# A change to a kernel

A Trainium2 kernel in raw Bass. Each change is traced through the code before it is run; then its result is given, and at the end why.

## The inputs

From the reference program:

~~~python
D_MODEL = 1024
BATCH = 1
SEQ = 512
DEPTH = 1
CHUNK = 64
Q_BLOCK = 128
MEM_TOKENS = 256
D_MIX = D_MODEL
RWKV_HEAD = 64
RWKV_WIDTH = D_MIX // 2
RWKV_HEADS = RWKV_WIDTH // RWKV_HEAD
DECAY_LORA = 64
AAA_LORA = 64
GATE_LORA = 128
RWKV_COLS = 3 * RWKV_WIDTH + DECAY_LORA + AAA_LORA + GATE_LORA
GN_EPS = 64e-5
DIFF_WIDTH = D_MIX - RWKV_WIDTH
DIFF_HEADS = 4
DIFF_VDIM = DIFF_WIDTH // DIFF_HEADS
DIFF_QKDIM = DIFF_VDIM // 2
DIFF_COLS = 3 * DIFF_WIDTH
D_IN_TOTAL = RWKV_COLS + DIFF_COLS
MEM_HEADS = 4
MEM_HEAD_DIM = D_MODEL // MEM_HEADS
D_FF = 4 * D_MODEL
RMS_EPS = 1e-5
NEG_INF = -1e30
DEPTH_2 = 2
HEAD_DIM = 128
EPS = 1e-6
N_HEADS_A = 4
A_WIDTH = N_HEADS_A * HEAD_DIM
IDX_HEADS = 8
IDX_DIM = 64
IDX_TOPK_MAX = 256
N_HEADS_B = 4
GLA_DK = 64
GLA_DV = 128
GLA_GATE_RANK = 16
GLA_TAU = 16.0
B_WIDTH = N_HEADS_B * GLA_DV
N_HEADS_C = 8
C_WIDTH = N_HEADS_C * HEAD_DIM
SB_QBLOCK = 128
ROPE_THETA = 500000.0
ROPE_FRACTION = 4
D_FF_2 = 4 * D_MODEL
def setup_inputs(seed=0):
    out = dict(first_inputs(seed))
    for name, value in second_inputs(seed + 1).items():
        if name != "x":
            out[name + "_2"] = value
    return out
def setup_inputs(seed=0):
    import zlib
    import numpy as np
    out = dict(_drawn_inputs(seed))
    spreads = {}
    factors = {'a0': 2.705,
     'k_k': 2.719,
     'lnx_b': 4.222,
     'norm_mem_w': 6.081,
     'norm_src_w': 4.614,
     'gq_a_2': 8.0,
     'gk_a_2': 8.0,
     'g_gla_2': 6.909,
     'gq_c_2': 8.0,
     'gk_c_2': 8.0}
    for name, (base, spread) in spreads.items():
        noise = np.random.default_rng([zlib.crc32(name.encode()), seed]).standard_normal(out[name].shape)
        drawn = base * np.exp(spread * noise) if base else spread * noise
        out[name] = __import__('jax').numpy.asarray(drawn.astype(out[name].dtype))
    for name, factor in factors.items():
        out[name] = (out[name] * factor).astype(out[name].dtype)
    return out
~~~

## The kernel

This version passes the check below. Parts that the changes do not touch are left out, as marked.

~~~python
from contextlib import ExitStack
import math
import numpy as np
import concourse.bass as bass
from concourse import mybir
F32 = mybir.dt.float32
F32R = mybir.dt.float32r
ACT = mybir.ActivationFunctionType
ALU = mybir.AluOpType
AX = mybir.AxisListType
LN_EXP = "natural_log_exp_and_others"
P = 128
# ... lines 13 to 70 left out
    row, col = i[:, None], i[None, :]
# ... lines 72 to 117 left out
        self.sems, self.own, self.n, self.latest = sems, own, {}, None
    def inc(self, name=None):
        name = name or self.own
        self.n[name] = self.n.get(name, 0) + 1
        self.latest = (self.sems[name], self.n[name])
        return self.sems[name], 1
def build(nc, x_d, mem_d, w_d, c_d, v_d, out_d):
    ctx = ExitStack()
    with ctx:
        def sb(name, shape):
            return ctx.enter_context(nc.sbuf_tensor(name, shape, F32))
        PART = 16
        def sb_both(name, shape):
            offset = nc.sbuf_base
            t = sb(name, shape)
            return t, [nc.alloc_sbuf_tensor_at(f"{name}_r{a}", [P, min(PART, shape[1] - a), S], F32R, offset=offset + a * S * 4)
                       for a in range(0, shape[1], PART)]
        H = sb("H", [P, KT, S])
        HN, (HNR,) = sb_both("HN", [P, KT, S])
        W = sb("W", [P, RING, KT * P])
        WH = ctx.enter_context(nc.sbuf_tensor("WH", [P, 2, KT * P], F32R))
        WL = ctx.enter_context(nc.sbuf_tensor("WL", [P, 2, KT * P], F32R))
        NA = 64
        AR, AR_PARTS = sb_both("AR", [P, NA, S])
        C = sb("C", [P, N_CONST])
        V = sb("V", [P, N_VEC])
        SM = sb("SM", [P, 192])
        PB = [ctx.enter_context(nc.psum_tensor(f"PB{i}", [P, S], F32)) for i in range(8)]
        names = ["w_used", "w_round", "w_split", "x_hi", "x_lo", "vt_ev", "vt_tr", "hid_sq", "hid_hi", "half_h", "act_step",
                 "dve_step", "stage", "mem_in", "c_in", "c_rest", "v_in", "stored", "norm_h", "norm_sq", "norm_acc", "norm_ms",
                 "norm_rs", "norm_out", "sq_used", "fin_sq", "fin_used", "fin_rs1", "fin_ms2", "fin_rs2", "rs_ab", "rs_tok", "rs_tok_ev",
                 "ev_act", "ev_dve", "c_ev", "lora_in", "kk_sq", "bonus_in", "prep_mm", "prep_act", "prep_dve", "sig_ready",
                 "kkln_in", "kk_rs", "cs_ready", "exp_ready", "exp_used", "lam_in", "lam_mm", "lam_exp", "sc_mm", "sc_max",
                 "sc_exp", "prob", "tr_mm", "tr_ev", "pv_mm", "o_ev", "on_sq", "on_mm", "on_rs", "on_out", "ch_in", "ch_tr",
                 "ch_trev", "tu_mm", "tu_in", "aq_mm", "aq_ev", "bq_mm", "bq_ev", "l_in", "lv_x", "lv_xev", "lv_tu", "lv_tev",
                 "lv_uev", "p1_mm", "p1_ev", "ta_mm", "ta_ev", "w1_mm", "w1_ev", "g_ev", "sa_mm",
                 "sa_ev", "gu_mm", "y_mm", "y_ev", "gn_mm", "gn_c", "gn_sq", "gn_ln", "gn_rs", "mix_out", "relu", "mlp_a",
                 "rope_mm", "rope_ev", "iw_tr", "iw_ev", "gate_mm", "gate_in", "gate_ln", "gb_ready", "idx_mm", "idx_r",
                 "idx_acc", "a_sq", "a_mm", "a_rs", "a_sc", "lv_d", "lv_e", "lv_in", "lvl_mm", "lvl_ev", "g_eb", "g_ed",
                 "gla_out", "g_ede", "ke_in", "ke_tr", "ke_ev", "kv2_mm", "sh_ev", "go_mm", "go_sq", "go_nm", "go_ln", "go_rs",
                 "go_ev", "c_sq", "c_nm", "c_rs", "c_sc", "c_rln", "c_abs", "c_exp", "c_l", "c_nl", "c_la", "c_prob"]
        sems = {n: ctx.enter_context(nc.semaphore(n)) for n in names}
        x_in = [ctx.enter_context(nc.semaphore(f"x_in{i}")) for i in range(KT // 2)]
        slot_loaded = [ctx.enter_context(nc.semaphore(f"slot_loaded{i}")) for i in range(RING)]
        def cst(name, a=0, b=None):
            o, n = CO[name]
            return C[:, o + a:o + (n if b is None else b)]
        def vec(name, a=0, b=None):
            o, n = VO[name]
            return V[:, o + a:o + (n if b is None else b)]
        def sc(name):
            return cst("scalars", SC[name], SC[name] + 1)
        flat = AR[:, :, :].rearrange("p a n -> p (a n)")
        PW = S + 1
        PX = flat[:, 0:14 * PW].rearrange("p (m n) -> p m n", n=PW)
        LORA, GD, K0, R0, V0 = 0, 1, 2, 6, 10
        SIG, CS, AG, KK, BON, GT = (AR[:, a:a + 4, :] for a in (15, 19, 23, 27, 31, 35))
        TMP = AR[:, 39:41, :]
        DQ, DK, DV = (AR[:, a:a + 4, :] for a in (41, 45, 49))
        SQ, ACC, LN, RS = AR[:, 48:56, :], AR[:, 56, :], AR[:, 57, :], AR[:, 58, :]
# ... lines 178 to 189 left out
            s0 += len(STEPS[a])
            e0 += len(STEPS[a]) * MAPS[a]
        PIPE = 3
        N_MIX, N_SRC, N_MEM, N_MLP, N_FINAL, N_FFN0, N_MIX1, N_FFN1 = range(8)
        RES = {N_MEM: 0, N_MLP: 8, N_FINAL: 16, N_FFN0: 24, N_MIX1: 32, N_FFN1: 40, None: 48}
        RSN = (N_MLP, N_FFN0, N_FFN1)
        RS_DONE = {N_MIX: 1, N_SRC: 2, N_MEM: 3, N_MLP: 4, N_FFN0: 5, N_MIX1: 6, N_FFN1: 7}
        SQ_USE = {N_MLP: 0, N_FFN0: 1, N_MIX1: 2, N_FFN1: 3}
        LAMP, LAME, NLAM, SUBW, KA1 = SM[:, 0:2], SM[:, 2:4], SM[:, 4:5], SM[:, 5:6], SM[:, 6:10]
        ECH = SM[:, 16:48].rearrange("p (a c) -> p a c", c=8)
        def nmax(i, m=0, n=1):
            return SM[:, 48 + 2 * (i % 4) + m:48 + 2 * (i % 4) + m + n]
        def psum_of(i, m=0, n=1):
            return SM[:, 56 + 2 * (i % 4) + m:56 + 2 * (i % 4) + m + n]
        def recip(i, m=0, n=1):
            return SM[:, 64 + 2 * (i % 4) + m:64 + 2 * (i % 4) + m + n]
        def tile(t):
            return slice(t * P, (t + 1) * P)
        def pk(a, n=1, w=None):
            return AR[:, a:a + n, :].rearrange("p a (h n) -> p (a h) n", n=w)
        AQ_, BQ_, TU_, X_, L_ = ((41, 43), (45, 47), (49, 21), 51, (52, 53))
# ... lines 211 to 218 stand in the diff
        MT, MN = mview[:, 0:8, :], mview[:, 8:16, :]
        MK = AR[:, 8:12, :].rearrange("p a (b m) -> p (a b) m", m=MEM)
        MV = AR[:, 19:23, :].rearrange("p (t a) n -> p t (a n)", t=2)
        MNH = arr(40, 44).rearrange("p a (b m) -> p (a b) m", m=MEM)
        MNL = arr(4, 8).rearrange("p a (b m) -> p (a b) m", m=MEM)
        MQ, MO = AR[:, 48:56, :], AR[:, 40:48, :]
        MPR, MPT = AR[:, 32:34, :], AR[:, 34:36, :]
        SPLITS = {"mix": [53, 54, 55, 56, 57, 59, 60, 58], "src": None, "out": range(24, 32), "mem": range(24, 32),
                  "mo": range(0, 8), "mlp0": range(48, 56), "ab": [34, 56, 57, 58, 59, 60, 61, 62],
                  "oab": range(18, 26), "mlp1": range(40, 48), "c": range(48, 56), "oc": range(8, 16),
                  "mlp2": range(40, 48)}
        ORDER = {"oab": (4, 5, 6, 7, 0, 1, 2, 3)}
        def k_order(x):
            return ORDER.get(x, range(KT))
        SPLIT_NO = {name: n for n, name in enumerate(SPLITS)}
        def x_full(x, k):
            return MN[:, k, :] if x == "src" else MO[:, k, :] if x == "mo" else CQ[:, k, :] if x == "oc" else HN[:, k, :]
        def x_hi(x, k):
            return MNH[:, k, :] if x == "src" else arr(SPLITS[x][k], SPLITS[x][k] + 1)[:, 0, :]
        def x_lo(x, k):
            plane = 40 + k if x == "mo" else k if x == "oc" else 48 + k if x == "mlp1" else None
            return MNL[:, k, :] if x == "src" else HNR[:, k, :] if plane is None else arr(plane, plane + 1)[:, 0, :]
# ... lines 241 to 264 left out
        EVD = {i: n + 1 for n, i in enumerate([*range(5, 18), *range(26, 30)])}
# ... lines 266 to 296 left out
        def _(pool):
            pool.wait_ge(sems["c_in"], 16)
            for u in range(STREAM_UNITS):
# ... lines 300 to 305 left out
                pool.tensor_tensor(WL[:, u % 2, :], w, WH[:, u % 2, :].bitcast(F32), ALU.subtract)\
                    .then_inc(sems["w_split"], 1)
        @block.scalar
        def _(act):
# ... lines 310 to 392 left out
            def tr_evac(name, j, n, bank=0):
# ... lines 394 to 397 left out
                f(PT_of(name)[:, j % 2, 0:n * P], PB[bank][:, 0:n * P], ACT.Copy).then_inc(*A.inc("tr_ev"))
# ... lines 399 to 428 left out
            def tokens_ev(t, n, bank):
                act.wait_ge(sems["ch_tr"], 4 * t + n + 1)
                f((TOKA, TOKV, TOKB, TOKK)[n][t % 2], PB[bank][:, :].rearrange("p (a n) -> p a n", n=P), ACT.Copy)\
                    .then_inc(*A.inc("ch_trev"))
            def level_ev(t, l):
# ... lines 434 to 436 left out
                f(AR[:, TU_[t % 2] + 1, :], PB[2][:, :], ACT.Copy).then_inc(*A.inc("lv_uev"))
# ... lines 438 to 444 left out
            for t in range(TT):
# ... lines 446 to 456 left out
                act.wait_ge(sems["p1_mm"], t + 1)
                f(P1, PB[6][:, :].rearrange("p (a n) -> p a n", n=P), ACT.Copy).then_inc(*A.inc("p1_ev"))
                level_ev(t, 4)
                act.wait_ge(sems["ta_mm"], t + 1)
                for c in range(2):
                    f(TA[:, 4 * c:4 * c + 4, :], PB[4 + c][:, 0:256].rearrange("p (a n) -> p a n", n=64), ACT.Copy)\
                        .then_inc(*A.inc("ta_ev"))
                act.wait_ge(sems["w1_mm"], t + 1)
                f(W1, PB[2][:, :].rearrange("p (a n) -> p a n", n=P), ACT.Copy, scale=-1.0).then_inc(*A.inc("w1_ev"))
# ... lines 466 to 561 left out
            def scaled_tokens(dst, bank):
                for t in range(TT):
                    ins = f(dst[:, tile(t)], PB[bank][:, tile(t)], ACT.Copy, scale=RSTOK[:, t:t + 1])
                ins.then_inc(*A.inc("ev_act"))
            def head_rstd(j, bank, out, done, nm, nr):
# ... lines 567 to 569 left out
                f(out, PB[bank][:, :], ACT.Ln, scale=1.0 / P, bias=sc("eps2")).then_inc(*A.inc())
# ... lines 571 to 676 left out
            for r in C_ROUNDS:
# ... lines 678 to 708 left out
                if r % 2 == 0 and hd < 8:
                    for c, x in enumerate((CQ, CK)):
# ... lines 711 to 734 left out
        def _(dve):
# ... lines 736 to 741 left out
            def tt(out, a, b, op):
                return dve.tensor_tensor(out, a, b, op)
# ... lines 744 to 749 left out
            def add_squares(n, k, w=S):
                dve.wait_ge(sems["norm_sq"], n * KT + k + 1)
                if k:
                    dve.wait_ge(*D.latest)
                    tt(ACC[:, 0:w], SQ[:, 0, 0:w] if k == 1 else ACC[:, 0:w], SQ[:, k, 0:w], ALU.add)\
                        .then_inc(*D.inc("norm_acc" if k == KT - 1 else None))
            def rest(x, k, n=None):
                dve.wait_ge(sems["x_hi"], SPLIT_NO[x] * KT + (k if n is None else n) + 1)
                tt(x_lo(x, k), x_full(x, k), x_hi(x, k).bitcast(F32), ALU.subtract).then_inc(*D.inc("x_lo"))
# ... lines 759 to 766 left out
            def residual(n, unit, bank, per=1):
                for k in range(KT):
                    dve.wait_ge(sems["w_used"], UNIT[unit] + per * (k + 1))
                    tt(H[:, k, :], H[:, k, :], PB[bank(k)][:, :], ALU.add).then_inc(*D.inc("norm_h"))
# ... lines 771 to 775 left out
            def split_residual(n, unit, bank, x, w, sq, acc, per=1):
                base = SPLIT_NO[x] * KT
                for k in range(KT + 1):
                    if k < KT:
                        dve.wait_ge(sems["w_used"], UNIT[unit] + per * (k + 1))
                        tt(H[:, k, :], H[:, k, :], PB[bank(k)][:, :], ALU.add).then_inc(*D.inc("norm_h"))
                    if k:
                        dve.wait_ge(sems["x_hi"], base + k)
                        stt(x_lo(x, k - 1), H[:, k - 1, :], w(k - 1), x_hi(x, k - 1).bitcast(F32), ALU.mult, ALU.subtract)\
                            .then_inc(*D.inc("x_lo"))
                    if k >= 2:
# ... lines 787 to 789 left out
                        tt(acc, acc, sq[:, (k - 1) % 2, :], ALU.add).then_inc(*D.inc("norm_acc" if k == KT else "sq_used"))
            def hidden(n, half):
# ... lines 792 to 795 left out
                for j in range(17):
# ... lines 797 to 801 left out
                    if j:
                        dve.wait_ge(sems["hid_hi"], done + j)
                        tt(MAL[:, j - 1, :], RL[:, (j - 1) % 2, :], MAH[:, j - 1, :].bitcast(F32), ALU.subtract)\
                            .then_inc(*D.inc("mlp_a"))
            def mlp(n):
                hidden(n, 0)
                for k in range(KT):
                    dve.wait_ge(sems["w_used"], UNIT[f"down{n}a"] + 2 * (k + 1))
                    tt(H[:, k, :], H[:, k, :], PB[6 + k % 2][:, :], ALU.add).then_inc(*D.inc("half_h"))
# ... lines 811 to 817 left out
            ts(KA1, vec("k_a"), -1.0, 1.0, ALU.mult, ALU.add).then_inc(*D.inc())
# ... lines 819 to 825 left out
            tt(NLAM, LAME[:, 1:2], LAME[:, 0:1], ALU.subtract).then_inc(*D.inc())
            dve.wait_ge(*D.latest)
            ts(NLAM, NLAM, 0.2, None, ALU.subtract).then_inc(*D.inc())
            def shift(m, name=None):
                dve.wait_ge(sems["ev_act"], m + 1)
                cur = PX[:, m, 1:PW]
                tt(TMP[:, m % 2, :], PX[:, m, 0:S], cur, ALU.subtract).then_inc(*D.inc())
                dve.wait_ge(*D.latest)
                stt(cur, TMP[:, m % 2, :], vec("mu", m, m + 1), cur, ALU.mult, ALU.add).then_inc(*D.inc(name))
# ... lines 835 to 844 left out
            for m in range(R0, 14):
                shift(m)
            for p in range(4):
                dve.wait_ge(sems["prep_act"], 4 + p + 1)
                ts(TMP[:, p % 2, :], AG[:, p, :], vec("k_a", p, p + 1), KA1[:, p:p + 1], ALU.mult, ALU.add).then_inc(*D.inc())
# ... lines 850 to 852 left out
                stt(BON[:, p, :], PX[:, R0 + p, 1:PW], vec("r_k", p, p + 1), PX[:, K0 + p, 1:PW], ALU.mult, ALU.mult)\
# ... lines 854 to 863 left out
            for p in range(4):
                dve.tensor_tensor_scan(CS[:, p, :], cst("reset64"), SIG[:, p, :], 0.0, ALU.mult, ALU.add).then_inc(*D.inc())
                dve.wait_ge(*D.latest)
                tt(SIG[:, p, :], CS[:, p, :], SIG[:, p, :], ALU.subtract).then_inc(*D.inc("cs_ready"))
# ... lines 868 to 870 left out
            for p in range(4):
# ... lines 872 to 875 left out
                tt(PX[:, R0 + p, 1:PW], PX[:, R0 + p, 1:PW], CS[:, p, :], ALU.mult).then_inc(*D.inc())
            dve.tensor_copy(ECH, CS[:, :, 63::64]).then_inc(*D.inc())
            dve.wait_ge(*D.latest)
            steps = STEPS["diff"]
            for i in range(len(steps) + PIPE + 2):
                if i < len(steps):
# ... lines 882 to 884 left out
                    for pb in banks:
                        tt(pb[:, w - 64:w], pb[:, w - 64:w], cst("chunk_bias"), ALU.add).then_inc(*D.inc())
                    dve.wait_ge(*D.latest)
                    for m, pb in enumerate(banks):
                        rd(nmax(i, m), pb[:, 0:w], ALU.max, negate=True).then_inc(*D.inc("sc_max" if m else None))
                j = i - 1
                if 0 <= j < len(steps):
                    w = (steps[j][1] + 1) * P
                    dve.wait_ge(sems["sc_exp"], 2 * (j + 1))
                    dve.reciprocal(recip(j, 0, 2), psum_of(j, 0, 2)).then_inc(*D.inc())
                    dve.wait_ge(*D.latest)
                    tt(recip(j, 1), recip(j, 1), NLAM, ALU.mult).then_inc(*D.inc())
                    dve.wait_ge(*D.latest)
                    ts(PR2[:, j % 2, 0:w], PR2[:, j % 2, 0:w], recip(j, 1), None, ALU.mult).then_inc(*D.inc())
                    dve.wait_ge(*D.latest)
                    stt(PR1[:, j % 2, 0:w], PR1[:, j % 2, 0:w], recip(j, 0), PR2[:, j % 2, 0:w], ALU.mult, ALU.add)\
                        .then_inc(*D.inc("prob"))
                j = i - PIPE - 1
                if 0 <= j < len(steps) and steps[j][1] == TT - 1:
                    h = steps[j][0]
                    dve.wait_ge(sems["on_rs"], h + 1)
                    stt(HN[:, 4 + h, :], PB[2 + h % 2][:, :], SUBW, OLN, ALU.mult, ALU.mult).then_inc(*D.inc("on_out"))
            end_stage()
# ... lines 908 to 915 stand in the diff
                o = CO[name][0]
                return C[:, o:o + P].rearrange("p (k n) -> p k n", k=2).unsqueeze(2).to_broadcast([P, 2, 4, 64])
            eye8 = cst("eye64").unsqueeze(1).to_broadcast([P, 8, 64])
            eye24 = cst("eye64").unsqueeze(1).unsqueeze(1).to_broadcast([P, 2, 4, 64])
            def decays(t):
                ech = ECH[:, :, 2 * t:2 * t + 2].unsqueeze(3).to_broadcast([P, 4, 2, 64])
                for src, dst in ((AG[:, :, tile(t)], BP), (PX[:, K0:K0 + 4, 1 + t * P:1 + (t + 1) * P], KP)):
                    tt(dst.rearrange("p a (c n) -> p a c n", n=64), src.rearrange("p a (c n) -> p a c n", n=64), ech, ALU.mult)\
                        .then_inc(*D.inc("ch_in"))
            def masked(t, name, plane, banks, mask):
                dve.wait_ge(sems[name + "_mm"], t + 1)
                for q in range(2):
                    tt(quads(AR[:, plane + q, :], 2), quads(PB[banks[q]][:, :], 2), pair_mask(mask), ALU.mult)\
                        .then_inc(*D.inc(name + "_ev"))
            def first_inverse(t):
                dve.wait_ge(sems["tu_mm"], t + 1)
                dst = [AR[:, TU_[t % 2]:TU_[t % 2] + 2, 256 * q:256 * q + 256].rearrange("p k (e n) -> p k e n", n=64) for q in range(2)]
                for q in range(2):
                    tt(dst[q], quads(PB[5 + q][:, :], 2), pair_mask("m_low0"), ALU.mult).then_inc(*D.inc())
                dve.wait_ge(*D.latest)
                for q in range(2):
                    tt(dst[q], eye24, dst[q], ALU.subtract).then_inc(*D.inc("tu_in"))
            def lower(t, l):
                dve.wait_ge(sems["aq_ev"], 2 * t + 2)
                m = cst("m_up", 64 * l, 64 * l + 64).unsqueeze(1).unsqueeze(1).to_broadcast([P, 2, 4, 64])
                tt(quads(AR[:, L_[l % 2], :], 2), AR[:, AQ_[t % 2]:AQ_[t % 2] + 2, 0:256].rearrange("p k (e n) -> p k e n", n=64), m,
                   ALU.mult).then_inc(*D.inc("l_in"))
            def correction(t, l):
                dve.wait_ge(sems["lv_x"], 5 * t + l + 1)
# ... lines 945 to 962 stand in the diff
            fade(0)
            decays(0)
            first_inverse(0)
            masked(0, "aq", AQ_[0], (3, 7), "m_strict")
            lower(0, 0)
            masked(0, "bq", BQ_[0], (1, 6), "m_strict")
            for t in range(TT):
                correction(t, 0)
                if t:
                    innovation(2 * t - 2)
                lower(t, 1)
                if t < 3:
                    first_inverse(t + 1)
                correction(t, 1)
                if t:
                    next_state(2 * t - 2)
                lower(t, 2)
                if t:
                    innovation(2 * t - 1)
                correction(t, 2)
                lower(t, 3)
# ... lines 984 to 990 left out
                if t < 3:
                    masked(t + 1, "aq", AQ_[(t + 1) % 2], (3, 7), "m_strict")
                    lower(t + 1, 0)
                    masked(t + 1, "bq", BQ_[(t + 1) % 2], (1, 6), "m_strict")
# ... lines 995 to 997 left out
            for p in range(4):
                dve.wait_ge(sems["gn_mm"], p + 1)
                stt(HN[:, p, :], PB[p][:, :], -1.0 / 64, HN[:, p, :], ALU.mult, ALU.add).then_inc(*D.inc("gn_c"))
# ... lines 1001 to 1008 left out
            for p in range(4):
                stt(HN[:, p, :], HN[:, p, :], vec("lnx_b", p, p + 1), BON[:, p, :], ALU.add, ALU.add).then_inc(*D.inc())
# ... lines 1011 to 1037 left out
            for k in range(KT + 1):
                if k < KT:
                    dve.wait_ge(sems["w_used"], UNIT["down0b"] + 2 * (k + 1))
                    tt(H[:, k, :], H[:, k, :], PB[6 + k % 2][:, :], ALU.add).then_inc(*D.inc("norm_h"))
                if k:
                    dve.wait_ge(sems["x_hi"], base + k)
                    stt(x_lo("ab", k - 1), H[:, k - 1, :], GFM[:, k - 1:k], x_hi("ab", k - 1).bitcast(F32), ALU.mult, ALU.subtract)\
                        .then_inc(*D.inc("x_lo"))
                if k >= 2:
# ... lines 1047 to 1049 left out
                    tt(ACC1, ACC1, FSQ1[:, (k - 1) % 2, :], ALU.add).then_inc(*D.inc())
                    tt(ACC2, ACC2, FSQ2[:, (k - 1) % 2, :], ALU.add).then_inc(*D.inc("norm_acc" if k == KT else "fin_used"))
# ... lines 1052 to 1063 left out
            def rope(j):
# ... lines 1065 to 1070 left out
                tt(x, x, T1, ALU.add).then_inc(*D.inc("rope_ev"))
# ... lines 1072 to 1090 left out
            for p in range(2):
                dve.wait_ge(sems["gate_mm"], p + 1)
                ts(GE[0][:, p, :], PB[4 + p][:, :], vec("b_gate", p, p + 1), None, ALU.add).then_inc(*D.inc("gate_in"))
            dve.wait_ge(sems["gate_ln"], 1)
            stt(GB, GE[0], 0.0, GE[1], ALU.min, ALU.subtract).then_inc(*D.inc())
            dve.wait_ge(*D.latest)
            for p in range(2):
                dve.tensor_tensor_scan(GE[0][:, p, :], cst("reset128"), GB[:, p, :], 0.0, ALU.mult, ALU.add).then_inc(*D.inc())
            dve.wait_ge(*D.latest)
            dve.tensor_copy(GB, GE[0]).then_inc(*D.inc("gb_ready"))
            def rel(l, dst):
                s = LEVELS[l]
                g = GB.rearrange("p a (g n) -> p (a g) n", n=2 * s)
                tt(dst.rearrange("p a (g n) -> p (a g) n", n=2 * s), g, g[:, :, s - 1:s].to_broadcast([P, 1024 // (2 * s), 2 * s]),
                   ALU.subtract).then_inc(*D.inc("lv_d"))
# ... lines 1106 to 1108 left out
            for n, (t, h) in enumerate(INDEX_STEPS):
# ... lines 1110 to 1115 left out
                else:
                    dve.wait_ge(*D.latest)
                    stt(SCORE[:, t, 0:w], RLU[:, n % 2, 0:w], IW[:, t, h:h + 1], SCORE[:, t, 0:w], ALU.mult, ALU.add)\
                        .then_inc(*D.inc("idx_acc"))
            dve.wait_ge(*D.latest)
            for t in range(1, TT):
                w = (t + 1) * P
                tt(SCORE[:, t, w - 64:w], SCORE[:, t, w - 64:w], cst("chunk_bias"), ALU.add).then_inc(*D.inc())
            dve.wait_ge(sems["idx_mm"], 24)
            b3 = GB.rearrange("p a (t n) -> p (a t) n", n=P)
            tt(GED.rearrange("p a (t n) -> p (a t) n", n=P), b3[:, :, P - 1:P].to_broadcast([P, 8, P]), b3, ALU.subtract)\
# ... lines 1127 to 1141 left out
            def topk_end(t):
# ... lines 1143 to 1148 left out
                dve.tensor_reduce(NGT, s, AX.X, ALU.add).then_inc(*D.inc())
                dve.tensor_tensor_scan(WORK[:, 0:w], cst("ones", 0, 1).to_broadcast([P, w]), EQ[:, 0:w], 0.0, ALU.mult, ALU.add)\
                    .then_inc(*D.inc())
                dve.wait_ge(*D.latest)
                ts(NGT, NGT, -1.0, 128.0, ALU.mult, ALU.add).then_inc(*D.inc())
# ... lines 1154 to 1156 left out
                tt(s, s, EQ[:, 0:w], ALU.add).then_inc(*D.inc())
                dve.wait_ge(*D.latest)
                ts(s, s, -1.0, -NEG, ALU.add, ALU.mult).then_inc(*D.inc())
            rounds = [(t, n) for t in range(1, TT) for n in range(16)]
            for i in range(11, 27):
                if 12 <= i < 18:
                    evict(i)
                if i in LEVEL_AT:
                    l = LEVEL_AT[i]
                    mask = cst("gla_mask", 7 * P, 8 * P) if l == 0 else cst("gla_mask", (l - 1) * P, l * P)
                    for n in range(4):
                        dve.wait_ge(sems["lvl_mm"], 4 * l + n + 1)
                        dst, src = (x.rearrange("p (a n) -> p a n", n=P) for x in (ATT[:, n, :], PB[4 + n][:, :]))
                        if l == 0:
                            tt(dst, src, mask.unsqueeze(1).to_broadcast([P, 4, P]), ALU.mult).then_inc(*D.inc("lvl_ev"))
                        else:
                            dve.copy_predicated(dst, mask.bitcast(mybir.dt.uint32).unsqueeze(1).to_broadcast([P, 4, P]), src)\
# ... lines 1174 to 1194 left out
            for t in range(3):
                dve.wait_ge(sems["kv2_mm"], max(t + 1, 2))
                bank, o = (6, 256 * t) if t < 2 else (7, 0)
                dve.wait_ge(sems["g_eb"], 1)
                if t == 0:
                    dve.tensor_copy(GSH[:, 1, :], PB[bank][:, o:o + 256]).then_inc(*D.inc("sh_ev"))
                else:
                    dve.wait_ge(*D.latest)
                    for p in range(2):
                        e = t * P + P - 1
                        stt(GSH[:, t + 1, p * P:(p + 1) * P], GSH[:, t, p * P:(p + 1) * P], GEB[:, p, e:e + 1],
                            PB[bank][:, o + p * P:o + (p + 1) * P], ALU.mult, ALU.add)\
# ... lines 1207 to 1216 left out
            for i in range(len(steps) + 1):
                if i < len(steps):
# ... lines 1219 to 1222 left out
                    if t == 0:
                        tt(pb[:, 64:P], pb[:, 64:P], cst("chunk_bias"), ALU.add).then_inc(*D.inc())
                    else:
                        tt(pb[:, 0:w], pb[:, 0:w], SCORE[:, t, 0:w], ALU.add).then_inc(*D.inc())
# ... lines 1227 to 1252 left out
            def stick(i):
# ... lines 1254 to 1260 left out
                stt(la, z[:, 0:w], 0.0, nl, ALU.max, ALU.add).then_inc(*D.inc("c_nl"))
# ... lines 1262 to 1264 left out
                dve.tensor_tensor_scan(rc[:, ::-1], cst("ones", 0, 1).to_broadcast([P, w]), la[:, ::-1], 0.0, ALU.mult, ALU.add)\
                    .then_inc(*D.inc())
                dve.wait_ge(*D.latest)
                tt(la, z[:, 0:w], rc, ALU.subtract).then_inc(*D.inc())
                dve.wait_ge(*D.latest)
                tt(la[:, w - P:w], la[:, w - P:w], cst("strict_bias"), ALU.add).then_inc(*D.inc("c_la"))
# ... lines 1271 to 1286 left out
            for k in range(KT):
                dve.wait_ge(sems["w_used"], UNIT["down2b"] + 2 * (k + 1))
                tt(H[:, k, :], H[:, k, :], PB[6 + k % 2][:, :], ALU.add).then_inc(*D.inc("norm_h"))
        @block.tensor
        def _(pe):
# ... lines 1292 to 1301 left out
            def take(b):
                if free[b] is not None:
                    pe.wait_ge(sems[free[b][0]], free[b][1])
                    free[b] = None
            def mm(out, lhsT, rhs, start=True, stop=True, **k):
                return pe.matmul(out, lhsT, rhs, start=start, stop=stop, **k)
# ... lines 1308 to 1357 left out
            def to_tokens(bank, src, n, ev, tiles=TT):
                pe.wait_ge(sems["vt_ev"], n + 1)
                take(bank)
                for t in range(tiles):
                    last = tr(PB[bank][:, tile(t)], src(t))
                last.then_inc(*T.inc("vt_tr"))
                free[bank] = ("ev_act", ev)
            def norm_sum(n, width=S):
                pe.wait_ge(sems["norm_acc"], n + 1)
                take(4)
                if n == N_FINAL:
                    take(5)
                    mm(PB[4][:, :], cst("ones"), ACC1)
                    mm(PB[5][:, :], cst("ones"), ACC2).then_inc(*T.inc("norm_ms"))
                    free[4], free[5] = ("fin_rs1", 1), ("fin_ms2", 1)
                    return
                mm(PB[4][:, 0:width], cst("ones"), ACC[:, 0:width]).then_inc(*T.inc("norm_ms"))
                free[4] = ("norm_rs", RS_DONE[n])
            def first_unit(bank, x, u, norm=None):
                take(bank)
                pe.wait_ge(sems["w_split"], u + 1)
                for wi, xi in ((0, 0), (1, 0), (0, 1)):
                    for n, k in enumerate(k_order(x)):
                        if wi == 0:
                            pe.wait_ge(sems[("x_hi", "x_lo")[xi]], SPLIT_NO[x] * KT + n + 1)
                        ins = pe.matmul(PB[bank][:, :], (WH, WL)[wi][:, u % 2, tile(k)], (x_hi, x_lo)[xi](x, k),
# ... lines 1384 to 1387 left out
            def token_scale():
                take(4)
                for t in range(TT):
                    last = mm(PB[4][:, t:t + 1], (RSAB if unit[0] < UNIT["c_in"] else RS)[:, tile(t)], cst("ident", 0, 1))
# ... lines 1392 to 1395 left out
            mm(PB[7][:, 0:2], cst("ones"), LAMP).then_inc(*T.inc("lam_mm"))
            free[7] = ("lam_exp", 1)
            norm_sum(N_MIX)
            def prep(n, lhsT, rhs, w=S):
                b = 4 + n % 4
                take(b)
                mm(PB[b][:, :], lhsT, rhs).then_inc(*T.inc("prep_mm"))
# ... lines 1403 to 1426 left out
            for i in range(len(steps) + PIPE + 1):
                j = i - PIPE - 1
                if 0 <= j < len(steps) and steps[j][1] == TT - 1:
# ... lines 1430 to 1432 left out
                    mm(PB[1][:, :], cst("ones"), OSQ).then_inc(*T.inc("on_mm"))
                    free[1] = ("on_rs", h + 1)
                if i < len(steps):
# ... lines 1436 to 1439 left out
                    for m in range(2):
                        b = 4 + 2 * (i % 2) + m
                        take(b)
                        r = slice(64 * m, 64 * m + 64)
                        last = mm(PB[b][:, 0:w], DQ[r, h, tile(t)], DK[r, h, 0:w])
# ... lines 1445 to 1457 left out
                if 0 <= j < len(steps):
# ... lines 1459 to 1463 left out
                    for k in range(t + 1):
                        last = mm(PB[b][:, tile(t)], DV[:, h, tile(k)], PT[:, j % 2, tile(k)], start=k == 0, stop=k == t)
# ... lines 1466 to 1471 left out
            def px(m, t, lo=0, n=P):
                return PX[:, m, 1 + t * P + lo:1 + t * P + lo + n]
            def tokens(t, n, bank):
                if n >= 2:
                    pe.wait_ge(sems["ch_in"], 2 * t + n - 1)
                take(bank)
                for p in range(4):
                    src = (alpha(p, t), px(V0 + p, t), BP[:, p, :], KP[:, p, :])[n]
                    last = tr(PB[bank][:, tile(p)], src)
                last.then_inc(*T.inc("ch_tr"))
                free[bank] = ("ch_trev", 4 * t + n + 1)
            def chunk_products(t, name, banks, ev, *kinds):
                take(banks[0])
                take(banks[1])
                for e in range(4):
                    for k, (lhs, rhs, swap) in enumerate(kinds):
                        for c in range(2):
                            half = 1 - c if swap else c
                            for q in range(2):
                                r, o = slice(64 * q, 64 * q + 64), 256 * k + 64 * e
                                last = mm(PB[banks[q]][64 * half:64 * half + 64, o:o + 64], lhs(e, t)[r, 64 * c:64 * c + 64],
# ... lines 1493 to 1495 left out
            key, query = (lambda p, t: px(K0 + p, t)), (lambda p, t: px(R0 + p, t))
# ... lines 1497 to 1502 left out
            def corner(t, l):
# ... lines 1504 to 1506 left out
                for n in range(8):
                    for c in range(2):
                        last = mm(PB[0][64 * c:64 * c + 64, 64 * n:64 * n + 64], sub(L_[l % 2], 1 - c, n), sub(TU_[t % 2], 1 - c, n))
                last.then_inc(*T.inc("lv_x"))
                free[0] = ("lv_xev", 5 * t + l + 1)
            def widen(t, l):
                pe.wait_ge(sems["lv_xev"], 5 * t + l + 1)
                if l:
                    pe.wait_ge(sems["lv_uev"], 5 * t + l)
# ... lines 1516 to 1518 left out
                for n in range(8):
                    if l < 4:
                        for c in range(2):
                            mm(PB[1][64 - 64 * c:128 - 64 * c, 64 * n:64 * n + 64], sub(u, c, n), sub(X_, c, n))
                    for c in range(2):
                        last = mm(PB[2][64 * c:64 * c + 64, 64 * n:64 * n + 64], sub(X_, c, n), sub(u, c, n))
# ... lines 1525 to 1527 left out
                free[2] = ("lv_uev", 5 * t + l + 1)
            def value_terms(t):
# ... lines 1530 to 1532 left out
                for e in range(4):
                    for q in range(2):
                        for c in range(2):
                            r, v = slice(64 * c, 64 * c + 64), slice(64 * q, 64 * q + 64)
                            o = P * e + 64 * q
                            last = mm(PB[6][r, o:o + 64], sub(BQ_[t % 2] + q, c, e), TOKV[t % 2][r, e, v])
                last.then_inc(*T.inc("p1_mm"))
                free[6] = ("p1_ev", t + 1)
            def solved_alpha(t):
                pe.wait_ge(sems["lv_uev"], 5 * t + 5)
                pe.wait_ge(sems["ch_trev"], 4 * t + 1)
                take(4)
                take(5)
                for e in range(4):
                    for c in range(2):
                        for q in range(2):
                            r, v = slice(64 * c, 64 * c + 64), slice(64 * q, 64 * q + 64)
                            last = mm(PB[4 + c][v, 64 * e:64 * e + 64], TOKA[t % 2][r, e, v], sub(TU_[t % 2] + 1, c, 4 * q + e))
                last.then_inc(*T.inc("ta_mm"))
                free[4], free[5] = ("ta_ev", 2 * t + 1), ("ta_ev", 2 * t + 2)
            def solved_values(t):
                pe.wait_ge(sems["p1_ev"], t + 1)
                take(2)
                for e in range(4):
                    for q in range(2):
                        for c in range(2):
                            r, v = slice(64 * c, 64 * c + 64), slice(64 * q, 64 * q + 64)
                            o = P * e + 64 * q
                            last = mm(PB[2][r, o:o + 64], sub(TU_[t % 2] + 1, c, 4 * q + e), P1[r, e, v])
                last.then_inc(*T.inc("w1_mm"))
                free[2] = ("w1_ev", t + 1)
            def state_read(c):
                t, r = c // 2, slice(64 * (c % 2), 64 * (c % 2) + 64)
                pe.wait_ge(sems["ta_ev"], 2 * t + 2)
# ... lines 1567 to 1604 stand in the diff
            for n in range(4):
                tokens(0, n, (7, 3, 7, 5)[n])
            a_products(0)
            b_products(0)
            for t in range(TT):
                corner(t, 0)
                if t:
                    state_read(2 * t - 2)
                widen(t, 0)
                if t < 3:
                    first_products(t + 1)
                corner(t, 1)
                if t:
                    state_add(2 * t - 2)
                widen(t, 1)
# ... lines 1620 to 1625 stand in the diff
                if t:
# ... lines 1627 to 1634 stand in the diff
                    tokens(t + 1, 2, 7)
                corner(t, 4)
                if t < 3:
                    tokens(t + 1, 3, 5)
                value_terms(t)
                widen(t, 4)
                if t < 3:
                    a_products(t + 1)
                solved_alpha(t)
                if t < 3:
                    b_products(t + 1)
# ... lines 1646 to 1654 stand in the diff
            for p in range(4):
                mm(PB[p][:, :], cst("bd_ones"), HN[:, p, :]).then_inc(*T.inc("gn_mm"))
                free[p] = ("gn_c", p + 1)
            for p in range(4):
                pe.wait_ge(sems["gn_sq"], p + 1)
                take(4 + p)
                mm(PB[4 + p][:, :], cst("bd_ones"), SIG[:, p, :]).then_inc(*T.inc("gn_mm"))
                free[4 + p] = ("gn_ln", p + 1)
            take(4)
            norm_sum(N_SRC, MEM)
            evb = 26
            project(8, 0, "ev_act", "src", width=MEM, evbase=evb)
            project(8, 0, "norm_h", "out", evbase=RES[N_MEM])
            for m in range(9):
                if m < 8:
                    project(1, m, "vt_ev", "src", first=False, width=MEM, evbase=VT["mem"] + m)
                if m == 0:
                    take(4)
                    norm_sum(N_MEM)
                if m:
                    to_tokens(5 + (m - 1) % 2, lambda t: MV[:, t, tile(m - 1)], VT["mem"] + m - 1, evb + 8 + m, 2)
            project(2, 6, "ev_act", "mem", evbase=evb + 16, banks=8)
            steps = STEPS["mem"]
            b0 = BASE["mem"]
            for i in range(len(steps) + PIPE):
                if i < len(steps):
# ... lines 1681 to 1684 left out
                    for j in range(2):
                        last = mm(PB[b][:, 0:MEM], MQ[:, 2 * h + j, tile(t)], MK[:, 2 * h + j, :], start=j == 0, stop=j == 1)
# ... lines 1687 to 1699 left out
                if j >= 0:
# ... lines 1701 to 1704 left out
                    for d in range(2):
                        for k in range(2):
                            last = mm(PB[b][:, tile(d)], MV[:, k, h * MEM + d * P:h * MEM + (d + 1) * P], MPT[:, j % 2, tile(k)],
# ... lines 1708 to 1762 left out
            def rope_mm(j):
# ... lines 1764 to 1768 left out
                mm(PB[3][:, :], cst("rope_i" if j < 5 else "rope_a"), rope_plane(j)).then_inc(*T.inc("rope_mm"))
                free[3] = ("rope_ev", j + 1)
            for i in range(30):
# ... lines 1772 to 1782 left out
                if i == 7:
# ... lines 1784 to 1789 left out
                    for p in range(2):
                        take(4 + p)
                        mm(PB[4 + p][:, :], vec("gate_up", p * P, (p + 1) * P)[0:16], MISC[0:16, :]).then_inc(*T.inc("gate_mm"))
                        free[4 + p] = ("gate_in", p + 1)
                if 8 <= i < 12:
                    for n in range(6 * (i - 8), 6 * (i - 8) + 6):
# ... lines 1796 to 1799 left out
                        r = slice(64 * (h % 2), 64 * (h % 2) + 64)
                        take(b)
                        mm(PB[b][:, 0:(t + 1) * P], IQ[r, h // 2, tile(t)], IK[r, 0:(t + 1) * P]).then_inc(*T.inc("idx_mm"))
                        free[b] = ("idx_r", n + 1)
                if 11 <= i < 19:
# ... lines 1805 to 1807 left out
                    mm(PB[2][:, :], cst("ones"), SQA[:, j % 2, :]).then_inc(*T.inc("a_mm"))
                    free[2] = ("a_rs", j + 1)
                if i in LEVEL_AT:
# ... lines 1811 to 1815 left out
                    for n in range(4):
                        q, th = n // 2, n % 2
                        r = slice(64 * q, 64 * q + 64)
                        take(4 + n)
                        for e in range(4):
                            t, p = 2 * th + e // 2, e % 2
                            k_, q_ = (GK, GQ) if l == 0 else (GKE, GQE)
                            last = mm(PB[4 + n][:, tile(e)], k_[r, p, tile(t)], q_[r, p, tile(t)])
# ... lines 1824 to 1841 left out
                if i == 27:
                    pe.wait_ge(sems["ev_act"], EV3)
                    for t in range(3):
# ... lines 1845 to 1847 left out
                        for h in range(4):
                            r = slice(64 * (h % 2), 64 * (h % 2) + 64)
                            o = (256 * t if t < 2 else 0) + P * (h // 2)
                            last = mm(PB[6 + t // 2][r, o:o + P], GKT[:, t, h * 64:h * 64 + 64], GV[:, h, tile(t)])
# ... lines 1852 to 1854 left out
                if i == 28:
                    for h in range(4):
                        take(4 + h)
                        for t in range(TT):
                            th, e = t // 2, 2 * (t % 2) + h // 2
                            mm(PB[4 + h][:, tile(t)], GV[:, h, tile(t)], ATT[:, 2 * (h % 2) + th, tile(e)],
                               start=t == 0, stop=t == 0, skip_group_check=True)
                    pe.wait_ge(sems["sh_ev"], 3)
                    for h in range(4):
                        r = slice(64 * (h % 2), 64 * (h % 2) + 64)
                        for t in range(1, TT):
                            last = mm(PB[4 + h][:, tile(t)], GSH[r, t, P * (h // 2):P * (h // 2) + P], GQE[r, h // 2, tile(t)],
                                      start=False, stop=True, skip_group_check=True)
# ... lines 1868 to 1870 left out
            for h in range(4):
                pe.wait_ge(sems["go_sq"], h + 1)
                take(2 + h % 2)
                mm(PB[2 + h % 2][:, :], cst("ones"), GSQ[:, h, :]).then_inc(*T.inc("go_nm"))
# ... lines 1875 to 1878 left out
            for i in range(len(steps) + PIPE):
                if i < len(steps):
# ... lines 1881 to 1884 left out
                    mm(PB[b][:, 0:w], QA[:, h, tile(t)], KA[:, h, 0:w]).then_inc(*T.inc("sc_mm"))
# ... lines 1886 to 1896 left out
                if j >= 0:
# ... lines 1898 to 1901 left out
                    for k in range(t + 1):
                        last = mm(PB[b][:, 0:P], VA[:, h, tile(k)], APT[:, j % 2, tile(k)], start=k == 0, stop=k == t)
# ... lines 1904 to 1918 left out
            def c_norm(c, hd):
                pe.wait_ge(sems["c_sq"], 2 * hd + c + 1)
                take(7)
                mm(PB[7][:, :], cst("ones"), CSQ[:, c, :]).then_inc(*T.inc("c_nm"))
                free[7] = ("c_rln", 2 * hd + c + 1)
            for r in C_ROUNDS:
# ... lines 1925 to 1927 left out
                for i in (2 * r, 2 * r + 1):
                    if 0 <= i < len(steps):
# ... lines 1930 to 1934 left out
                        mm(PB[b][:, 0:w], CQ[:, h, tile(t)], CK[:, h, 0:w]).then_inc(*T.inc("sc_mm"))
# ... lines 1936 to 1938 left out
                for j in (2 * r - 6, 2 * r - 5):
                    if j >= 0:
# ... lines 1941 to 1945 left out
                        for k in range(t + 1):
                            last = mm(PB[1][:, tile(j % 2)], CV[:, h, tile(k)], CPT[:, j % 4, tile(k)], start=k == 0, stop=k == t)
# ... lines 1948 to 1972 left out
def stream(i):
# ... lines 1974 to 1993 left out
    for n, (up, down) in enumerate(((i["w_up"][0], i["w_down"][0]), (i["w_up_2"][0], i["w_down_2"][0]),
# ... lines 1995 to 2003 left out
def vectors(i):
# ... lines 2005 to 2023 left out
    for n, key in enumerate(("lam_q1", "lam_q2", "lam_k1", "lam_k2")):
# ... lines 2025 to 2046 left out
~~~

## The check

Each version is built for the chip and then run in the instruction-level simulator with its race detector on. The run must end, and the outputs must be finite and agree with the reference within bounds. A version can fail by a data race, a semaphore race, a deadlock, NaN or inf, wrong values, a read of memory that it has not written, or a refusal by the build. The simulator fills memory that was never written with NaN and refuses most reads of bytes that still belong to an earlier tile.

## Change 1, to the kernel above

~~~diff
--- before.py
+++ after.py
@@ -211,8 +211,8 @@
         TOKA, TOKB, TOKK, TOKV = ([pk(a, 1, 128) for a in ab] for ab in ((54, 63), (55, 56), (57, 58), (59, 60)))
         BP, KP = pk(61, 1, 128), pk(62, 1, 128)
         TA, W1, SA, P1 = pk(39, 1, 64), pk(40, 1, 128), pk(18, 1, 128), pk(20, 1, 128)
-        GS = [pk(a, 1, 128) for a in (15, 16, 17)]
-        TG = pk(19, 1, 128)
+        GS = [AR[:, a, 0:256].rearrange("p (a n) -> p a n", n=64) for a in (15, 16, 17)]
+        TG = AR[:, 19, 0:256].rearrange("p (a n) -> p a n", n=64)
         def sub(plane, half, n):
             return AR[64 * half:64 * half + 64, plane, 64 * n:64 * n + 64]
         mview = AR[:, 0:8, :].rearrange("p a (b m) -> p (a b) m", m=MEM)
@@ -908,8 +908,6 @@
             for g in GS:
                 dve.memset(g, 0.0).then_inc(*D.inc())
             dve.wait_ge(*D.latest)
-            def four(bank):
-                return PB[bank][:, :].rearrange("p (a n) -> p a n", n=P)
             def quads(x, n):
                 return x.rearrange("p (k e n) -> p k e n", k=n, n=64)
             def pair_mask(name):
@@ -945,18 +943,17 @@
                 tt(AR[:, X_, :].rearrange("p (a n) -> p a n", n=64), eye8, PB[0][:, :].rearrange("p (a n) -> p a n", n=64), ALU.subtract)\
                     .then_inc(*D.inc("lv_xev"))
             def fade(c):
-                tt(TG, GS[c % 3], ECH[:, :, c:c + 1].to_broadcast([P, 4, P]), ALU.mult).then_inc(*D.inc())
+                tt(TG, GS[c % 3], ECH[:, :, c:c + 1].to_broadcast([P, 4, 64]), ALU.mult).then_inc(*D.inc())
             def innovation(c):
                 r = slice(64 * (c % 2), 64 * (c % 2) + 64)
                 dve.wait_ge(sems["w1_ev"], c // 2 + 1)
                 dve.wait_ge(sems["sa_mm"], c + 1)
-                tt(SA[r], W1[r], four(3)[r], ALU.subtract).then_inc(*D.inc("sa_ev"))
+                for q in range(2):
+                    tt(SA[r, :, 64 * q:64 * q + 64], W1[r, :, 64 * q:64 * q + 64],
+                       PB[(3, 7)[q]][r, 0:256].rearrange("p (a n) -> p a n", n=64), ALU.subtract).then_inc(*D.inc("sa_ev"))
             def next_state(c):
                 dve.wait_ge(sems["gu_mm"], c + 1)
-                g1 = GS[(c + 1) % 3]
-                tt(g1[0:64, :, 0:64], TG[0:64, :, 0:64], four(4)[0:64, :, 0:64], ALU.add).then_inc(*D.inc())
-                tt(g1[64:128, :, 64:128], TG[64:128, :, 64:128], four(4)[64:128, :, 64:128], ALU.add)\
-                    .then_inc(*D.inc("g_ev"))
+                tt(GS[(c + 1) % 3], TG, PB[4][:, 0:256].rearrange("p (a n) -> p a n", n=64), ALU.add).then_inc(*D.inc("g_ev"))
                 dve.wait_ge(*D.latest)
                 fade(c + 1)
                 dve.wait_ge(*D.latest)
@@ -1567,38 +1564,50 @@
                 if c:
                     pe.wait_ge(sems["g_ev"], c)
                 take(3)
+                take(7)
                 for p in range(4):
-                    last = mm(PB[3][r, tile(p)], TA[:, 4 * (c % 2) + p, :], GS[c % 3][:, p, :])
+                    for q in range(2):
+                        v = slice(64 * q, 64 * q + 64)
+                        last = mm(PB[(3, 7)[q]][r, 64 * p:64 * p + 64], TA[v, 4 * (c % 2) + p, :], GS[c % 3][v, p, :])
                 last.then_inc(*T.inc("sa_mm"))
-                free[3] = ("sa_ev", c + 1)
+                free[3], free[7] = ("sa_ev", 2 * c + 1), ("sa_ev", 2 * c + 2)
                 if c < 7:
                     take(4)
                     pe.wait_ge(sems["ch_trev"], 4 * t + 4)
                     for p in range(4):
-                        mm(PB[4][:, tile(p)], TOKK[t % 2][r, p, :], TOKV[t % 2][r, p, :], start=p == 0, stop=False, skip_group_check=True)
+                        for q in range(2):
+                            v = slice(64 * q, 64 * q + 64)
+                            mm(PB[4][v, 64 * p:64 * p + 64], TOKK[t % 2][r, p, v], TOKV[t % 2][r, p, v], start=p == 0, stop=False,
+                               skip_group_check=True)
             def state_add(c):
                 t, r = c // 2, slice(64 * (c % 2), 64 * (c % 2) + 64)
-                pe.wait_ge(sems["sa_ev"], c + 1)
+                pe.wait_ge(sems["sa_ev"], 2 * c + 2)
                 for p in range(4):
-                    last = mm(PB[4][:, tile(p)], TOKB[t % 2][r, p, :], SA[r, p, :], start=False, stop=True, skip_group_check=True)
+                    for q in range(2):
+                        v = slice(64 * q, 64 * q + 64)
+                        last = mm(PB[4][v, 64 * p:64 * p + 64], TOKB[t % 2][r, p, v], SA[r, p, v], start=False, stop=True,
+                                  skip_group_check=True)
                 last.then_inc(*T.inc("gu_mm"))
                 free[4] = ("g_ev", c + 1)
-            def y_chunk(t):
-                pe.wait_ge(sems["sa_ev"], 2 * t + 2)
+            def y_state(t):
+                pe.wait_ge(sems["g_ev"], 2 * t + 1)
                 take(5)
                 take(6)
+                for p in range(4):
+                    for c in range(2):
+                        for q in range(2):
+                            v = slice(64 * q, 64 * q + 64)
+                            mm(PB[5 + c][v, 64 * p:64 * p + 64], GS[(2 * t + c) % 3][v, p, :], px(R0 + p, t, 64 * c, 64)[v],
+                               start=p == 0, stop=False, skip_group_check=True)
+            def y_chunk(t):
+                pe.wait_ge(sems["sa_ev"], 4 * t + 4)
                 for e in range(4):
-                    for i, (x, plane) in enumerate(((SA, AQ_[t % 2]), (TOKV[t % 2], BQ_[t % 2]))):
+                    for x, plane in ((SA, AQ_[t % 2]), (TOKV[t % 2], BQ_[t % 2])):
                         for c in range(2):
                             for q in range(2):
                                 r, v = slice(64 * c, 64 * c + 64), slice(64 * q, 64 * q + 64)
-                                mm(PB[5 + c][v, 64 * e:64 * e + 64], x[r, e, v], sub(plane + q, c, 4 + e),
-                                   start=e == 0 and i == 0, stop=False, skip_group_check=True)
-            def y_state(t):
-                for p in range(4):
-                    for c in range(2):
-                        last = mm(PB[5 + c][:, 64 * p:64 * p + 64], GS[(2 * t + c) % 3][:, p, :], px(R0 + p, t, 64 * c, 64),
-                                  start=False, stop=True, skip_group_check=True)
+                                last = mm(PB[5 + c][v, 64 * e:64 * e + 64], x[r, e, v], sub(plane + q, c, 4 + e),
+                                          start=False, stop=True, skip_group_check=True)
                 last.then_inc(*T.inc("y_mm"))
                 free[5], free[6] = ("y_ev", 2 * t + 1), ("y_ev", 2 * t + 2)
             first_products(0)
@@ -1620,6 +1629,8 @@
                 if t:
                     state_read(2 * t - 1)
                 corner(t, 2)
+                if t:
+                    y_state(t - 1)
                 if t < 3:
                     tokens(t + 1, 0, 7)
                 widen(t, 2)
@@ -1627,8 +1638,6 @@
                     state_add(2 * t - 1)
                     y_chunk(t - 1)
                 corner(t, 3)
-                if t:
-                    y_state(t - 1)
                 widen(t, 3)
                 if t < 3:
                     tokens(t + 1, 1, 3)
@@ -1646,9 +1655,9 @@
                 solved_values(t)
             state_read(6)
             state_add(6)
+            y_state(3)
             state_read(7)
             y_chunk(3)
-            y_state(3)
             pe.wait_ge(sems["y_ev"], 8)
             for b in range(4):
                 take(b)
~~~

### Trace

1. The hunks, in order.
 - `GS` and `TG` go from `[P,4,128]` to `[P,4,64]` views on AR planes 15, 16, 17 and 19, columns 0:256.
 - The DVE helper `four` is removed.
 - `fade` broadcasts to 64 columns. `innovation` becomes two subtractions from banks 3 and 7, each with a `sa_ev` increment. `next_state` becomes one add from `PB[4][:, 0:256]`.
 - `state_read` also takes bank 7 and splits by head q. Its key/value products split into 64×64 blocks in bank 4.
 - `state_add` waits for `2 * c + 2` and splits likewise.
 - `y_state` now opens the group in banks 5 and 6, after a `g_ev` wait. `y_chunk` closes it with `y_mm`.
 - `y_state(t - 1)` moves from after `corner(t, 3)` to after `corner(t, 2)`. `y_state(3)` moves before `state_read(7)`.

2. Do the packed views hold the right blocks? The old GS was block diagonal, with head 2p+q in rows 64q..64q+63 and the same columns. The new GS keeps those rows with local columns 0..63. The bank 4 product is `TOKK[r,p,v]` transposed times `TOKV[r,p,v]`, written to `PB[4][v, 64p:64p+64]`: key rows by value columns of one head. Every byte of `[128, 256]` is written over p=0..3 and q=0,1, so the full-width `next_state` reads only written PSUM. The memset covers each whole GS view, and columns 256:512 of those planes are not read through the new views. The removed zero blocks are not needed when the contraction covers one head.

3. Does `state_read` match `innovation`? For c=1, r is 64:128. `TA[v, 4+p, :]` with `GS[1][v,p,:]` gives 64 tokens by 64 values at `PB[3 or 7][64:128, 64p:64p+64]`. The subtraction takes `W1[r,:,64q:64q+64]`; `solved_values` wrote W1's source at offset `P*e+64q`, so the columns agree. The DVE operands all start at partition 64 and one input is in PSUM. The shapes are `[64,4,64]` three times.

4. Are the `sa_ev` counts consistent? After `innovation(c)` the count is 2c+2. c=0 gives 2, c=3 gives 8, c=7 gives 16. `state_add(c)` waits for 2c+2. `y_chunk(t)` needs chunk 2t+1 and waits for 4t+4 = 2(2t+1)+2. `free[3]` waits for 2c+1, after the q=0 read of bank 3; `free[7]` waits for 2c+2, after the q=1 read. All printed users carry the new scale. DVE is the only printed incrementer.

5. Who else holds bank 7? In loop t=1, `a_products(1)` used banks 3 and 7 in the previous trip, and the DVE reads them in `masked(1,"aq")` before its trip 1. `state_read(0)` takes both. `state_read(1)` takes bank 7 at `sa_ev` 2, then `tokens(2,0,7)` takes it at `sa_ev` 4. `innovation(1)` supplies that 4, needing `w1_ev` 1 from trip 0 and `sa_mm` 2, already issued. Ahead of it on DVE are `correction(1,1)`, `next_state(0)` and `lower(1,2)`; their PE suppliers `corner(1,1)` and `state_add(0)` also come earlier. No cycle forms. After `state_read(7)`, bank 7's next taker `take(4 + p)` with p=3 waits for `sa_ev` 16, exactly the total.

6. Are the PSUM flags right in bank 4? `start=p==0` fires for q=0 on partitions 0:64 and for q=1 on 64:128. The Trainium skill's PSUM page says `first_mm` clears bits of the bank only on the quadrants written, so the second start leaves the first head's bits alone. p=1..3 find clear bits and overwrite. `state_add` then finds set bits and adds.

7. The same question for banks 5 and 6, where the opener changed. In `y_state`, p=0 gives one start for each (c, q), meaning bank 5+c and partitions v. All four regions are cleared once, then all four 64-column blocks are written. `y_chunk` uses `start=False` for both terms, so it adds twice. `GS[v,p,:]` transposed times `px(R0+p,...)[v]` gives values by tokens on rows v, the same layout as `x[r,e,v]` transposed times the masked product. The result is the old sum in another order.

8. Does anything touch banks 5 or 6 between opener and closer? In loop t: `y_state(t-1)`, `tokens(t+1,0,7)`, `widen(t,2)` on banks 1 and 2, `state_add(2t-1)` on bank 4, `y_chunk(t-1)`. At the end it is `state_read(7)` on banks 3 and 7; c=7 skips bank 4. Nothing intrudes. `take(5)` and `take(6)` now happen in `y_state`; for t<3 the preceding use is `first_products(t+1)`, whose DVE consumer `first_inverse(t+1)` runs before `correction(t,1)`. For t=3 at the end, the holders are `solved_alpha` on 5 (`ta_ev`) and `value_terms` on 6 (`p1_ev`), both evacuated without needing y.

9. Could row tiles collide? The skill warns that two TensorE writes from different row tiles into one bank × quadrant collide. In `state_read`, heads q=0 and q=1 share output partitions r but use banks 3 and 7. In `y_state`, row tile q writes only its own partitions v, so the quadrants differ. In bank 4 every product of one c has row tile c%2. From `y_state` to `y_chunk`, bank 5 changes row tile on 64:128, but `widen` and `state_add`, or `state_read(7)` and an `sa_ev` wait, stand between; `state_add` itself waits for DVE.

10. Is the state live when `y_state` reads it? `y_state(t)` needs states 2t and 2t+1. `next_state(2t)` produces the later one at `g_ev` 2t+1, which is the wait. For t=0: states 0 and 1, `g_ev` 1. For t=3: states 6 and 7, `g_ev` 7, supplied by `next_state(6)` after `state_add(6)`. Slot 2t%3 is next overwritten by state 2t+3, from `next_state(2t+2)`, which waits for `gu_mm` 2t+3; that matmul is issued after `y_state(t)`. The Trainium skill says matmuls complete in program order, so the read is finished.

11. SA and token reuse. `innovation(2t)` overwrites SA's lower half only after `sa_mm` 2t+1, incremented by a PE instruction behind `y_chunk(t-1)`. `tokens(t+1,1,3)` refills TOKV's old buffer after `y_chunk(t-1)` too. `y_mm` rises earlier than before, which cannot starve the ACT evacuation; its printed lines are left out, and its bank layout is unchanged.

12. Removing `four` leaves no printed use of it. DVE lines 984 to 990 and 995 to 997 are left out, so their calls are not judged.

13. Weighing: no fault follows from the printed lines. The riskiest new access is the early `y_state` accumulation into banks 5 and 6 from rotating GS slots; `pe.wait_ge(sems["g_ev"], 2 * t + 1)` with per-quadrant `start=p==0` closes it. The forecast is that the check passes.

Verdict before the run: it passes the check (chance of passing: 90 in 100).

### Result

The version failed with a data race.

~~~text
PsumBankConflict: PSUM bank conflict (core 0): PE WRITE(PB5) and the earlier PE WRITE(PB5) both use PSUM bank 5, partitions 64-95, and nothing orders them: the earlier instruction is PE instruction #1472 and engine PE is only synchronized with PE instructions through #1458. PSUM collision: two Tensor Engine matmuls from different row tiles (stationary operands at SBUF partitions 64 and 0, tiling mode 64x64) write the same PSUM bank quadrant (partitions 64-127 and 64-127) without ordering. The PE array runs different row tiles of one tiling mode concurrently; on trn2 this is NRT error 1004 (PSUM_COLLISION) at 4 or more fp32 columns per matmul and silently wrong sums at 1-2 columns.
Prior Instruction I-8762 :  PE Matmult out=[dt.float32@PB5_set+32960:[[512, 64], [1, 64]]] in=[dt.float32@AR_set+2101770:[[32768, 64], [1, 64]], dt.float32@AR_set+2105024:[[32768, 64], [1, 64]]] start_tensor_calc=False stop_tensor_calc=False tile_size=(64, 64) tile_position=(64, 64) 
Current Instruction I-8817 :  PE Matmult out=[dt.float32@PB5_set+32768:[[512, 64], [1, 64]]] in=[dt.float32@AR_set+21760:[[32768, 64], [1, 64]], dt.float32@AR_set+9280:[[32768, 64], [1, 64]]] start_tensor_calc=False stop_tensor_calc=True tile_size=(64, 64) tile_position=(0, 64) 
~~~

## Trying a fix

The prior write, PE5's +32960, is `y_state(0)`, p=3, q=1: GS plane 15, row tile 64, bank 5 columns from 192. The current write is `y_chunk(0)`, e=0, c=0, q=1: plane 42, row tile 0, same partitions 64-127. Bank 6 repeats this on 0-63. In trip t=1, `tokens(2, 0, 7)` and `y_chunk(0)` wait for `sa_ev` 4, but `innovation(1)` needs only `sa_mm` 2 from `state_read(1)`, issued before `y_state(0)`; `corner(1, 2)` also precedes it. Moving `y_state(t - 1)` after `corner(t, 2)`, with its split into row tiles, set this off. A repair can order its completion before `y_chunk`. Placed before `state_read(2 * t - 1)`, it precedes the `sa_mm` increment behind `sa_ev` 4t, as the tail already does, without another semaphore.

~~~diff
--- before.py
+++ after.py
@@ -1628,8 +1628,7 @@
                 widen(t, 1)
                 if t:
+                    y_state(t - 1)
                     state_read(2 * t - 1)
                 corner(t, 2)
-                if t:
-                    y_state(t - 1)
                 if t < 3:
                     tokens(t + 1, 0, 7)
~~~

`y_chunk(t - 1)` waits for `sa_ev` 4t, whose innovation waits for `sa_mm` 2t, now behind `y_state(t - 1)`; both banks are ordered. The earlier `g_ev` wait equals that of `state_read(2 * t - 1)`. The new risk is taking banks 5 and 6 sooner, but `first_inverse(t + 1)` precedes `next_state(2 * t - 2)` on DVE, and no count changes. Left-out `free` lines and a later hidden conflict remain the smaller risks. Chance of passing: 90 in 100.

The patched version passed the check.

The run confirms that this placement passes; the patched version was not run on a chip. The patch cures the fault, and both banks are covered. It gives up the change's slot after `corner(t, 2)`: `innovation(2 * t - 1)` now also waits behind `y_state`'s matmuls. Corrections: "PE5's" should be PB5's; `innovation(1)` needs `w1_ev` 1 as well as `sa_mm` 2; `first_inverse(t + 1)` exists only for t<3.

## Why change 1 failed

The rule, from the message and the skill's PSUM page: different row tiles of one tiling mode need explicit synchronisation per bank and quadrant. The same page reports error 1004 on trn2, so the hazard is a chip one; whether these two overlap in time there is not run.

In the kernel before change 1, `y_state` contracted all 128 rows, so it was no 64-row tile of the same mode.

The trace in hindsight. Step 9 found the exact place: "bank 5 changes row tile on 64:128". It then closed it with "`widen` and `state_add` ... stand between; `state_add` itself waits for DVE". The matmuls of `widen` and `state_add` in between order nothing here, and a wait on DVE helps only if it reaches back to `y_state`'s last matmul or to a PE matmul issued after it. `widen(1, 2)` waits for `lv_xev` 8, which reaches back only to `corner(1, 2)`; this fits the message's #1458, with `y_state`'s fourteenth matmul at #1472.

Step 9 also missed bank 6. Its tail case does hold: `state_read(7)` follows `y_state(3)`, and `sa_ev` 16 depends on its `sa_mm` 8. The three in-loop calls lacked that, and the patched version gives them the same order. Step 13 rested the riskiest access on `g_ev` and `start`, which order the state read and the flags, not the two row tiles. The counts in steps 4 and 5 stand.

To carry over. When two groups of row-tiled matmuls of one tiling mode write one bank, as after a full-height matmul is split, list row tile, bank and quadrant for both; where different row tiles write the same quadrant, trace the later group's wait to the completion of the earlier group's last matmul, or of a PE matmul issued after it.
